# A change to a kernel

A Trainium2 kernel in Tile for eight cores. Each change is traced through the code before it is run; then its result is given, and at the end why.

## The inputs

From the reference program:

~~~python
D_MODEL = 2048
BATCH = 1
SEQ = 256
DEPTH = 2
N_MIXERS = 2
SSD_EXPAND = 2
D_INNER = SSD_EXPAND * D_MODEL
HEAD_DIM = 64
N_HEADS = D_INNER // HEAD_DIM
N_GROUPS = 8
HEADS_PER_GROUP = N_HEADS // N_GROUPS
D_STATE = 128
CONV_WIDTH = 5
CHUNK = 128
D_BC = N_GROUPS * D_STATE
D_XBC = D_INNER + 2 * D_BC
D_IN_PROJ = D_INNER + D_XBC + 2 * N_HEADS
DT_MIN = 1e-3
DT_MAX = 1e-1
A_INIT_MIN = 1.0
A_INIT_MAX = 16.0
POOL_WINDOWS = (2, 4, 8, 16)
N_POOL_GROUPS = len(POOL_WINDOWS)
POOL_GROUP_DIM = D_MODEL // N_POOL_GROUPS
D_FF = 4 * D_MODEL
DEEPNORM_ALPHA = (2.0 * DEPTH) ** 0.25
DEEPNORM_BETA = (8.0 * DEPTH) ** -0.25
LN_EPS = 1e-5
RMS_EPS = 1e-5
N_SSD_LAYERS = (DEPTH + 1) // 2
N_POOL_LAYERS = DEPTH // 2
kernel_name = "bidir_ssd_pool_hybrid_deepnorm"
~~~

The reference program's inputs, by name, type and shape, before any split over the cores:

~~~text
x: bfloat16 [1, 256, 2048]
ssd_in_proj: bfloat16 [1, 2048, 10368]
ssd_conv_w: bfloat16 [1, 5, 1, 6144]
ssd_conv_b: bfloat16 [1, 6144]
ssd_dt_bias: bfloat16 [1, 2, 64]
ssd_A_log: bfloat16 [1, 2, 64]
ssd_D: bfloat16 [1, 64]
ssd_norm_w: bfloat16 [1, 4096]
ssd_out_proj: bfloat16 [1, 4096, 2048]
pool_w: bfloat16 [1, 4, 512, 512]
pool_b: bfloat16 [1, 4, 512]
pool_scale: bfloat16 [1, 2048]
mlp_w1: bfloat16 [2, 2048, 8192]
mlp_w2: bfloat16 [2, 8192, 2048]
ln_mix_g: bfloat16 [2, 2048]
ln_mix_b: bfloat16 [2, 2048]
ln_ffn_g: bfloat16 [2, 2048]
ln_ffn_b: bfloat16 [2, 2048]
~~~

## The kernel

This version passes the check below.

~~~python
import heapq
import numpy as np
import ml_dtypes
import concourse.bass as bass
from concourse import mybir
BF = mybir.dt.bfloat16
F32 = mybir.dt.float32
ALU = mybir.AluOpType
AF = mybir.ActivationFunctionType
ET = mybir.EngineType
ALPHA = 4.0 ** 0.25
GR = [list(range(8))]
EIGHT = ("core_a", "core_b", "hbm")
FOUR = ("core_a", "core_b")
P0 = [0, 104, 192, 256]
P1 = [0, 96, 184, 256]
def input_shard_spec():
    return {
        "ssd_out_proj": (None, EIGHT, None),
        "ssd_norm_w": (None, EIGHT),
        "ssd_D": (None, EIGHT),
        "mlp_w1": (None, None, EIGHT),
        "mlp_w2": (None, EIGHT, None),
        "pool_w": (None, FOUR, "hbm", None),
        "pool_b": (None, FOUR, None),
        "pool_scale": (None, FOUR),
    }
def _tables():
    p = np.arange(128)
    com = np.zeros((128, 148), np.float32)
    for h in range(8):
        com[h, (h % 2) * 64 : (h % 2) * 64 + 64] = 1.0
        com[h, 128 + h // 2] = 1.0
    for j in range(3):
        for dh in range(16):
            com[16 * j + dh, 132 + dh] = 1.0
            com[64 + 16 * j + dh, 132 + dh] = 1.0
    nch = len(P0) - 1
    per = np.zeros((8, 128, 80 + nch * 256), np.float32)
    t = np.arange(256)
    for g in range(8):
        for d in range(2):
            for h in range(8):
                per[g, d * 64 + g * 8 + h, 32 + d * 8 + h] = 1.0
        win = (2, 4, 8, 16)[g // 2]
        lo = np.clip(t - win // 2, 0, 256)
        hi = np.clip(t - win // 2 + win, 0, 256)
        band = np.zeros((256, 256))
        for tt in range(256):
            band[lo[tt] : hi[tt], tt] = 1.0 / (hi[tt] - lo[tt])
            band[tt, tt] -= 1.0
        for c in range(nch):
            n = P0[c + 1] - P0[c]
            per[g, 0:n, 80 + c * 256 : 80 + (c + 1) * 256] = band[P0[c] : P0[c + 1], :]
    return com.astype(ml_dtypes.bfloat16), per.astype(ml_dtypes.bfloat16)
class Stream:
    def __init__(self):
        self.t, self.q, self.n = 0.0, [], 0
    def spend(self, count, cols):
        self.t += count * max(26.0, cols / 1.95)
        self.poll()
    def push(self, gen, at):
        heapq.heappush(self.q, (at, self.n, gen))
        self.n += 1
    def spawn(self, gen):
        self.step(gen)
        return gen
    def step(self, gen):
        try:
            self.push(gen, self.t + next(gen))
        except StopIteration:
            pass
    def poll(self):
        while self.q and self.q[0][0] <= self.t:
            self.step(heapq.heappop(self.q)[2])
    def until(self, done):
        while not done():
            at, _, gen = heapq.heappop(self.q)
            self.t = max(self.t, at)
            self.step(gen)
def kernel(tc, ins, outs):
    nc = tc.nc
    with tc.sbuf_pool(name="sb", bufs=1) as P, tc.psum_pool(name="ps", bufs=8) as PS:
        with tc.manual_schedule(engines={ET.PE, ET.Activation, ET.DVE}):
            _body(tc, nc, ins, outs, P, PS)
def _body(tc, nc, ins, outs, P, PS):
    V, S, G, PE = nc.vector, nc.scalar, nc.gpsimd, nc.tensor
    com_np, per_np = _tables()
    com_d = nc.inline_tensor(com_np, name="com_tab")
    per_d = nc.inline_tensor(per_np, name="per_tab")
    st = Stream()
    early = tc.sbuf_pool(name="early", bufs=1)
    EP = early.__enter__()
    def bank(dt=F32):
        return PS.tile([128, 512 if dt == F32 else 1024], dt, tag="b", name="b")
    xin = P.tile([128, 4096], BF, tag="rt", bufs=1, name="xin")[:].rearrange("p (t f) -> p t f", t=2)
    xd = ins["x"][0, :, :].rearrange("(t p) f -> p t f", p=128)
    nc.sync.dma_start(out=xin[:, :, 0:1024], in_=xd[:, :, 0:1024])
    pid_s = nc.sync.partition_id()
    pid_a = nc.scalar.partition_id()
    pid_v = nc.vector.partition_id()
    wv = ins["ssd_in_proj"][0, :, :].rearrange("(k p) f -> p k f", p=128)
    def wtile():
        return P.tile([128, 8192], BF, tag="w", bufs=8, name="w")
    wxs = wtile()
    wxs3 = wxs[:].rearrange("p (k f) -> p k f", k=16)
    for hh in range(4):
        nc.sync.dma_start(
            out=wxs3[:, hh * 4 : hh * 4 + 4, :], in_=wv[:, hh * 4 : hh * 4 + 4, bass.ds(pid_s * 512 + 4096, 512)]
        )
        if hh == 0:
            nc.sync.dma_start(out=xin[:, :, 1024:2048], in_=xd[:, :, 1024:2048])
    wz = wtile()
    wz3 = wz[:].rearrange("p (j k f) -> p j k f", j=2, k=16)
    def wz_load(jj):
        for hh in range(2):
            nc.sync.dma_start(
                out=wz3[:, jj, hh * 8 : hh * 8 + 8, :],
                in_=wv[:, hh * 8 : hh * 8 + 8, bass.ds(pid_s * 512 + jj * 256, 256)],
            )
    wz_load(0)
    cw = EP.tile([5, 768], BF, name="cw")
    cb0 = EP.tile([1, 768], BF, name="cb0")
    cwd = ins["ssd_conv_w"][0, :, 0, :]
    cbd = ins["ssd_conv_b"]
    for src, dst in ((cwd, cw), (cbd, cb0)):
        nc.scalar.dma_start(out=dst[:, 0:512], in_=src[:, bass.ds(pid_a * 512, 512)])
        nc.scalar.dma_start(out=dst[:, 512:640], in_=src[:, bass.ds(pid_a * 128 + 4096, 128)])
        nc.scalar.dma_start(out=dst[:, 640:768], in_=src[:, bass.ds(pid_a * 128 + 5120, 128)])
    pr = EP.tile([16, 128], BF, name="pr")
    G.memset(pr[:], 0.0)
    G.dma_start(out=pr[0:1, :], in_=ins["ssd_dt_bias"][:, :, :].rearrange("a d h -> a (d h)"))
    G.dma_start(out=pr[1:2, :], in_=ins["ssd_A_log"][:, :, :].rearrange("a d h -> a (d h)"))
    G.dma_start(out=pr[2:6, :], in_=ins["ssd_norm_w"][0, :].rearrange("(j c) -> j c", c=128))
    G.dma_start(out=pr[6:7, 0:8], in_=ins["ssd_D"][:, :])
    G.dma_start(out=pr[7:11, :], in_=ins["pool_b"][0, 0, :].rearrange("(j c) -> j c", c=128))
    G.dma_start(out=pr[11:15, :], in_=ins["pool_scale"][0, :].rearrange("(j c) -> j c", c=128))
    com = P.tile([128, 148], BF, name="com")
    G.dma_start(out=com[:], in_=com_d[:, :])
    e2, j4, m16 = com[:, 0:128], com[:, 128:132], com[:, 132:148]
    pt = P.tile([128, per_np.shape[2]], BF, name="pt")
    nc.scalar.dma_start(out=pt[:], in_=per_d[bass.ds(pid_a, 1), :, :].rearrange("a p f -> (a p) f"))
    selw = pt[:, 0:80]
    band = pt[:, 80:].rearrange("p (c f) -> p c f", f=256)
    lnr = EP.tile([128, 128], BF, name="lnr")
    for a, nm in enumerate(("ln_mix_g", "ln_mix_b", "ln_ffn_g", "ln_ffn_b")):
        G.dma_start(out=lnr[a * 32 : a * 32 + 32, :], in_=ins[nm][:, :].rearrange("i (k p) -> (i k) p", p=128))
    wsm = wtile()
    wdt = wsm[:, 0:2048].rearrange("p (k f) -> p k f", k=16)
    wbc = wsm[:, 2048:6144].rearrange("p (k n f) -> p k n f", k=16, n=2)
    nc.sync.dma_start(out=wdt, in_=wv[:, :, 10240:10368])
    nc.sync.dma_start(out=wbc[:, :, 0, :], in_=wv[:, :, bass.ds(pid_s * 128 + 8192, 128)])
    nc.sync.dma_start(out=wbc[:, :, 1, :], in_=wv[:, :, bass.ds(pid_s * 128 + 9216, 128)])
    wz_load(1)
    wo = wtile()
    wo3 = wo[:].rearrange("p (j f) -> p j f", j=4)
    wod = ins["ssd_out_proj"][0, :, :].rearrange("(j p) f -> p j f", p=128)
    for hh in range(4):
        nc.sync.dma_start(out=wo3[:, hh, :], in_=wod[:, hh, :])
    W1, W2, paced = [], [], []
    def pace(ins_):
        if len(paced) >= 6:
            tc.add_manual_dep(
                ins_.ins, paced[-2].ins.name,
                mybir.DependencyInfo(mybir.DependencyClass.Sync, mybir.DependencyReason.DATA), reason="paced weights",
            )
        paced.append(ins_)
    pw = P.tile([128, 2, 512], BF, name="pw")
    for i in range(2):
        for lst, nm, kk, nk in ((W1, "mlp_w1", 16, 8), (W2, "mlp_w2", 8, 4)):
            wd = ins[nm][i, :, :].rearrange("(k p) f -> p k f", p=128)
            tiles = []
            for o in range(2):
                w = wtile()
                w3 = w[:].rearrange("p (k f) -> p k f", k=nk)
                c = nk // 4
                for hh in range(4):
                    pace(
                        nc.sync.dma_start(
                            out=w3[:, hh * c : hh * c + c, :], in_=wd[:, o * nk + hh * c : o * nk + hh * c + c, :]
                        )
                    )
                tiles.append(w3)
            lst.append(tiles)
        if i == 0:
            nc.sync.dma_start(out=pw[:], in_=ins["pool_w"][0, 0, :, :].rearrange("(k p) f -> p k f", p=128))
    warm = EP.tile([128, 512], BF, name="warm")
    V.memset(warm[:], 0.0)
    ones1 = P.tile([128, 256], BF, name="ones1")
    V.memset(ones1[:], 1.0)
    onesln = P.tile([128, 128], BF, name="onesln")
    V.memset(onesln[:], 1.0 / 2048.0)
    ident = P.tile([128, 128], BF, name="ident")
    G.affine_select(
        out=ident[:], in_=ones1[:, 0:128], compare_op=ALU.is_equal, fill=0.0, base=0, pattern=[[1, 128]],
        channel_multiplier=-1,
    )
    masks = P.tile([128, 2, 128], BF, name="masks")
    G.affine_select(
        out=masks[:, 0, :], in_=warm[:, 0:128], compare_op=ALU.is_ge, fill=-1e30, base=0, pattern=[[1, 128]],
        channel_multiplier=-1,
    )
    G.affine_select(
        out=masks[:, 1, :], in_=warm[:, 0:128], compare_op=ALU.is_ge, fill=-1e30, base=0, pattern=[[-1, 128]],
        channel_multiplier=1,
    )
    onesf = P.tile([128, 128], F32, name="onesf")
    G.memset(onesf[:], 1.0)
    nhalf = P.tile([128, 1], F32, name="nhalf")
    G.memset(nhalf[:], -0.5)
    fs = EP.tile([112, 256], BF, name="fs")
    G.memset(fs[:], 1.0)
    lc = P.tile([112, 256], BF, name="lc")
    G.memset(lc[:], 1.0)
    xp = EP.tile([128, 6, 260], BF, name="xp")
    G.memset(xp[:, :, 0:2], 0.0)
    G.memset(xp[:, :, 258:260], 0.0)
    wb = bank()
    for _ in range(9):
        PE.matmul(wb[:], lhsT=warm[:, 0:128], rhs=warm[:], start=True, stop=True)
    xT = P.tile([128, 16, 256], BF, name="xT")
    for hh in range(2):
        for t in range(2):
            b = bank(BF)
            for k in range(8):
                o = hh * 1024 + k * 128
                PE.transpose(b[:, k * 128 : (k + 1) * 128], xin[:, t, o : o + 128], ident[:])
            dst = xT[:, hh * 8 : hh * 8 + 8, t * 128 : (t + 1) * 128]
            (V.tensor_copy if t == 0 else S.copy)(dst, b[:].rearrange("p (k f) -> p k f", k=8))
    act = P.tile([128, 6, 256], BF, name="act")
    xsb = [bank() for _ in range(4)]
    def xs_mm(k0, k1):
        for k in range(k0, k1):
            for j in range(4):
                PE.matmul(
                    xsb[j][:, 0:256], lhsT=wxs3[:, k, j * 128 : (j + 1) * 128], rhs=xT[:, k, :],
                    start=k == 0, stop=k == 15,
                )
    xs_mm(0, 12)
    pc = bank(BF)
    for j in range(6):
        PE.transpose(pc[:, j * 8 : j * 8 + 5], cw[0:5, j * 128 : (j + 1) * 128], ident[0:5, 0:5])
    PE.transpose(pc[:, 64:80], pr[0:16, :], ident[0:16, 0:16])
    pcol = P.tile([128, 80], F32, name="pcol")
    V.tensor_copy(
        pcol[:, 0:48].rearrange("p (j k) -> p j k", k=8)[:, :, 0:5],
        pc[:, 0:48].rearrange("p (j k) -> p j k", k=8)[:, :, 0:5],
    )
    V.tensor_copy(pcol[:, 64:80], pc[:, 64:80])
    dtb, alog, normw, dcol = pcol[:, 64:65], pcol[:, 65:66], pcol[:, 66:70], pcol[:, 70:71]
    pbc, psc = pcol[:, 71:75], pcol[:, 75:79]
    nega = P.tile([128, 1], F32, name="nega")
    S.activation(out=nega[:], in_=alog, func=AF.Exp)
    V.tensor_scalar(out=nega[:], in0=nega[:], scalar1=-1.0, scalar2=None, op0=ALU.mult)
    dm = EP.tile([8, 4], BF, name="dm")
    V.tensor_scalar(out=dm[:], in0=j4[0:8, :], scalar1=dcol[0:8, :], scalar2=None, op0=ALU.mult)
    pbh = P.tile([128, 4], F32, name="pbh")
    V.scalar_tensor_tensor(out=pbh[:], in0=pbc, scalar=0.5, in1=psc, op0=ALU.mult, op1=ALU.mult)
    diag = EP.tile([128, 6, 5, 128], BF, name="diag")
    for j in range(6):
        for k in range(5):
            (V if j < 4 else G).tensor_scalar(
                out=diag[:, j, k, :], in0=ident[:], scalar1=pcol[:, j * 8 + k : j * 8 + k + 1], scalar2=0.5,
                op0=ALU.mult, op1=ALU.mult,
            )
    hbias = EP.tile([1, 768], BF, name="hbias")
    V.tensor_scalar(out=hbias[:], in0=cb0[:], scalar1=0.5, scalar2=None, op0=ALU.mult)
    m16f = EP.tile([112, 16], F32, name="m16f")
    V.tensor_copy(m16f[:], m16[0:112, :])
    xs_mm(12, 16)
    for j in range(4):
        (S.copy if j % 2 == 0 else V.tensor_copy)(xp[:, j, 2:258], xsb[j][:, 0:256])
    zs = P.tile([128, 4, 256], BF, name="zs")
    zw = P.tile([128, 4, 256], BF, name="zw")
    def z_mm(j, c0, c1):
        b = bank()
        cs, n = slice(c0 * 128, c1 * 128), (c1 - c0) * 128
        for k in range(16):
            PE.matmul(
                b[:, 0:n], lhsT=wz3[:, j // 2, k, (j % 2) * 128 : (j % 2) * 128 + 128], rhs=xT[:, k, cs],
                start=k == 0, stop=k == 15,
            )
        st.spend(16, n)
        th = P.tile([128, 256], BF, tag="zth", bufs=2, name="zth")
        S.activation(out=th[:, 0:n], in_=b[:, 0:n], func=AF.Tanh, scale=0.5)
        V.scalar_tensor_tensor(out=zs[:, j, cs], in0=th[:, 0:n], scalar=1.0, in1=b[:, 0:n], op0=ALU.add, op1=ALU.mult)
        V.tensor_scalar(out=zw[:, j, cs], in0=zs[:, j, cs], scalar1=normw[:, j : j + 1], scalar2=None, op0=ALU.mult)
    z_mm(0, 0, 2)
    z_mm(1, 0, 2)
    dps = bank()
    for k in range(16):
        PE.matmul(dps[:, 0:256], lhsT=wdt[:, k, :], rhs=xT[:, k, :], start=k == 0, stop=k == 15)
    def f32t(name):
        return EP.tile([128, 256], F32, name=name)
    ab, dt = f32t("ab"), f32t("dt")
    S.activation(out=ab[:], in_=dps[:, 0:256], func=AF.Abs, bias=dtb)
    V.tensor_scalar(out=dt[:], in0=dps[:, 0:256], scalar1=dtb, scalar2=0.0, op0=ALU.add, op1=ALU.max)
    S.activation(out=ab[:], in_=ab[:], func=AF.Exp, scale=-1.0)
    S.activation(out=ab[:], in_=ab[:], func=AF.Ln, bias=1.0)
    V.tensor_tensor(out=dt[:], in0=dt[:], in1=ab[:], op=ALU.add)
    da, fc, lnd = f32t("da"), f32t("fc"), f32t("lnd")
    V.tensor_scalar(out=lnd[:], in0=dt[:], scalar1=1e-38, scalar2=None, op0=ALU.max)
    S.activation(out=lnd[:], in_=lnd[:], func=AF.Ln)
    V.tensor_scalar(out=da[:], in0=dt[:], scalar1=nega[:], scalar2=None, op0=ALU.mult)
    V.tensor_tensor_scan(out=fc[:], data0=ones1[:], data1=da[:], initial=0.0, op0=ALU.mult, op1=ALU.add)
    tot = EP.tile([128, 1], F32, name="tot")
    V.tensor_copy(tot[64:128, :], fc[64:128, 255:256])
    V.tensor_tensor(out=fc[64:128, :], in0=da[64:128, :], in1=fc[64:128, :], op=ALU.subtract)
    V.tensor_scalar(out=fc[64:128, :], in0=fc[64:128, :], scalar1=tot[64:128, :], scalar2=None, op0=ALU.add)
    V.tensor_tensor(out=lnd[:], in0=lnd[:], in1=fc[:], op=ALU.subtract)
    splits = []
    for src in (fc, lnd):
        his = []
        for j in range(3):
            h = EP.tile([128, 256], BF, tag="split", bufs=6, name="split")
            V.tensor_copy(h[:], src[:])
            if j < 2:
                V.tensor_tensor(out=src[:], in0=src[:], in1=h[:], op=ALU.subtract)
            his.append(h)
        splits.append(his)
    bb = bank()
    for n in range(2):
        for k in range(16):
            PE.matmul(bb[:, n * 256 : (n + 1) * 256], lhsT=wbc[:, k, n, :], rhs=xT[:, k, :], start=k == 0, stop=k == 15)
    S.copy(xp[:, 4:6, 2:258], bb[:].rearrange("p (n f) -> p n f", n=2))
    def conv(js):
        cb = bank()
        for n, j in enumerate(js):
            o = cb[:, n * 256 : (n + 1) * 256]
            PE.matmul(o, lhsT=hbias[:, j * 128 : (j + 1) * 128], rhs=ones1[0:1, :], start=True, stop=False)
            for k in range(5):
                PE.matmul(o, lhsT=diag[:, j, k, :], rhs=xp[:, j, k : k + 256], start=False, stop=k == 4)
        th = EP.tile([128, 512], BF, tag="th", bufs=2, name="th")
        S.activation(out=th[:], in_=cb[:], func=AF.Tanh)
        V.scalar_tensor_tensor(
            out=act[:, js[0] : js[0] + 2, :].rearrange("p n f -> p (n f)"), in0=th[:], scalar=1.0, in1=cb[:],
            op0=ALU.add, op1=ALU.mult,
        )
    conv((0, 1))
    conv((2, 3))
    conv((4, 5))
    dpd = bank()
    PE.matmul(dpd[:, 0:4], lhsT=e2[0:8, :], rhs=dm[:], start=True, stop=True)
    dexp = P.tile([128, 4], F32, name="dexp")
    V.tensor_copy(dexp[:], dpd[:, 0:4])
    fps = bank()
    for j in range(3):
        o = 32 - 16 * j
        PE.matmul(fps[0:48, 0:256], lhsT=selw[:, o : o + 48], rhs=splits[0][j][:], start=j == 0, stop=j == 2)
    for j in range(3):
        o = 32 - 16 * j
        PE.matmul(fps[64:112, 256:512], lhsT=selw[:, o : o + 48], rhs=splits[1][j][:], start=j == 0, stop=j == 2)
    V.tensor_copy(fs[0:48, :], fps[0:48, 0:256])
    S.copy(lc[64:112, :], fps[64:112, 256:512])
    rt = P.tile([128, 4096], BF, tag="rt", bufs=1, name="rt")[0:112, :].rearrange("p (d f) -> p d f", d=16)
    for dh in (0, 1, 2, 3, 8, 9, 10, 11, 4, 5, 6, 7, 12, 13, 14, 15):
        V.tensor_scalar(out=rt[:, dh, :], in0=fs[:], scalar1=m16f[:, dh : dh + 1], scalar2=None, op0=ALU.mult)
    xr = P.tile([128, 2, 512], BF, name="xr")
    xps = bank(BF)
    for s in range(2):
        for j in range(4):
            PE.transpose(xps[:, s * 512 + j * 128 : s * 512 + (j + 1) * 128], act[:, j, s * 128 : (s + 1) * 128], ident[:])
    S.copy(xr[:].rearrange("p s f -> p (s f)"), xps[:])
    gps = bank()
    for s in range(2):
        PE.matmul(
            gps[:, s * 256 : (s + 1) * 256], lhsT=act[:, 4, s * 128 : (s + 1) * 128], rhs=act[:, 5, :],
            start=True, stop=True,
        )
    gs = P.tile([128, 2, 256], BF, name="gs")
    S.copy(gs[:].rearrange("p s f -> p (s f)"), gps[:])
    lnp = bank(BF)
    PE.transpose(lnp[:, 0:128], lnr[:], ident[:])
    lnc = P.tile([128, 4, 2, 16], F32, name="lnc")
    V.tensor_copy(lnc[:].rearrange("p a i k -> p (a i k)"), lnp[:, 0:128])
    early.__exit__(None, None, None)
    late = tc.sbuf_pool(name="late", bufs=1, reuse_waits="tile")
    LP = late.__enter__()
    def decay(d, s, c, hg):
        b = bank()
        v = b[:].rearrange("p (h m) -> p h m", h=4)
        dh = d * 8 + hg * 4
        PE.matmul(
            v, lhsT=lc[:, s * 128 : (s + 1) * 128], rhs=rt[:, dh : dh + 4, c * 128 : (c + 1) * 128],
            start=True, stop=s != c,
        )
        if s == c:
            PE.matmul(
                v, lhsT=ident[:], rhs=masks[:, d : d + 1, :].to_broadcast([128, 4, 128]), start=False, stop=True
            )
        e = P.tile([128, 4, 128], BF, tag="e", bufs=8, name="e")
        S.activation(out=e[:].rearrange("p h m -> p (h m)"), in_=b[:], func=AF.Exp)
        return e
    def gmul(e, s, c):
        V.tensor_tensor(
            out=e[:], in0=e[:], in1=gs[:, s : s + 1, c * 128 : (c + 1) * 128].to_broadcast([128, 4, 128]), op=ALU.mult
        )
    def decays(c):
        wd, wf = [], []
        for hg in range(2):
            ef = decay(0, c, c, hg)
            eb = decay(1, c, c, hg)
            eo = decay(c ^ 1, c ^ 1, c, hg)
            V.tensor_tensor(out=ef[:], in0=ef[:], in1=eb[:], op=ALU.add)
            gmul(ef, c, c)
            gmul(eo, c ^ 1, c)
            wd.append(ef)
            wf.append(eo)
        st.spend(10, 512)
        return wd, wf
    gy = P.tile([128, 4, 256], BF, name="gy")
    rs = P.tile([128, 256], F32, name="rs")
    rdone, rstart = [], {}
    def y_mm(c, ws):
        wd, wf = ws
        b = bank()
        for j in range(4):
            for hh in range(2):
                h = 2 * j + hh
                o = b[hh * 64 : hh * 64 + 64, j * 128 : (j + 1) * 128]
                PE.matmul(
                    o, lhsT=xr[:, c, h * 64 : (h + 1) * 64], rhs=wd[h // 4][:, h % 4, :], start=True, stop=False,
                    skip_group_check=True,
                )
                PE.matmul(
                    o, lhsT=xr[:, c ^ 1, h * 64 : (h + 1) * 64], rhs=wf[h // 4][:, h % 4, :], start=False, stop=True,
                    skip_group_check=True,
                )
        st.spend(16, 128)
        cs = slice(c * 128, (c + 1) * 128)
        yd = P.tile([128, 4, 128], BF, tag="yt", bufs=2, name="yd")
        for j in range(4):
            V.scalar_tensor_tensor(
                out=yd[:, j, :], in0=act[:, j, cs], scalar=dexp[:, j : j + 1], in1=b[:, j * 128 : (j + 1) * 128],
                op0=ALU.mult, op1=ALU.add,
            )
        V.tensor_tensor(out=gy[:, :, cs], in0=yd[:], in1=zw[:, :, cs], op=ALU.mult)
        V.tensor_tensor(out=yd[:], in0=yd[:], in1=zs[:, :, cs], op=ALU.mult)
        sq = P.tile([128, 4, 128], BF, tag="yt", bufs=2, name="sq")
        S.activation(out=sq[:], in_=yd[:], func=AF.Square)
        return sq
    def rms(c, sq):
        b = bank()
        for j in range(4):
            PE.matmul(b[:, 0:1], lhsT=sq[:, j, :], rhs=ones1[:, 0:1], start=j == 0, stop=j == 3)
        ms = P.tile([128, 1], F32, tag="ms", bufs=2, name="ms")
        V.tensor_scalar(out=ms[:], in0=b[:, 0:1], scalar1=1.0 / 512, scalar2=4e-5, op0=ALU.mult, op1=ALU.add)
        G.tensor_tensor(out=ms[:], in0=ms[:], in1=nhalf[:, 0:1], op=ALU.pow)
        dg = P.tile([128, 128], F32, tag="dg", bufs=1, name="dg")
        V.tensor_scalar(out=dg[:], in0=ident[:], scalar1=ms[:], scalar2=None, op0=ALU.mult)
        yield 1500
        b = bank()
        PE.matmul(b[:, 0:128], lhsT=onesf[:], rhs=dg[:], start=True, stop=True)
        S.copy(rs[:, c * 128 : (c + 1) * 128], b[:, 0:128])
        rdone.append(c)
    def exchange(dst, src, **kw):
        with tc.collective(replica_groups=GR, shared_outs=[dst], sems=1) as cc:
            inc = cc.remote_dma_broadcast_einops(dst, src, remote_sem=cc.sems[0], **kw)
            cc.wait_inc(cc.sems[0], inc, acquire=[dst])
    A2A = dict(rearrange="R p S f -> S p R f")
    def newpart(tk):
        return LP.tile([128, 8, 16, tk], BF, tag="part", bufs=2, name="part")
    def scatter(part, tk):
        recv = LP.tile([128, 8, 16 * tk], BF, tag="recv", bufs=2, name="recv")
        exchange(recv[:], part[:].rearrange("p s d t -> p s (d t)"), **A2A)
        return recv
    def reduce8(recv, tk):
        b = bank()
        F = 16 * tk
        for r in range(8):
            PE.matmul(b[:, 0:F], lhsT=ident[:], rhs=recv[:, r, :], start=r == 0, stop=r == 7)
        st.spend(8, F)
        return b
    def bc_t(ap, tk):
        return ap.unsqueeze(1).to_broadcast([128, 16, tk])
    def bc_d(ap, tk):
        return ap.unsqueeze(2).to_broadcast([128, 16, tk])
    def norm(b, res, tk, a, i, own):
        F = 16 * tk
        u = LP.tile([128, 16, tk], F32, tag="u", bufs=2, name="u")
        shp = dict(k=2) if len(res.shape) == 4 else None
        uo = u[:].rearrange("p (r k) t -> p r k t", k=2) if shp else u[:]
        bi = b[:, 0:F].rearrange("p (r k t) -> p r k t", k=2, t=tk) if shp else b[:, 0:F].rearrange("p (d t) -> p d t", t=tk)
        V.scalar_tensor_tensor(out=uo, in0=res, scalar=ALPHA, in1=bi, op0=ALU.mult, op1=ALU.add)
        us = LP.tile([128, 2, 16, tk], BF, tag="us", bufs=1, name="us")
        S.activation(out=us[:, 1, :, :], in_=u[:], func=AF.Square)
        V.tensor_copy(us[:, 0, :, :], u[:])
        yield 1400
        sp = bank()
        for d in range(16):
            PE.matmul(sp[:, 0 : 2 * tk], lhsT=onesln[:], rhs=us[:, :, d, :], start=d == 0, stop=d == 15)
        st.spend(16, 2 * tk)
        mv = LP.tile([128, tk], F32, tag="mv", bufs=2, name="mv")
        V.tensor_copy(mv[:], sp[:, 0:tk])
        vr = LP.tile([128, tk], F32, tag="vr", bufs=2, name="vr")
        S.activation(out=vr[:], in_=sp[:, 0:tk], func=AF.Square)
        V.tensor_tensor(out=vr[:], in0=sp[:, tk : 2 * tk], in1=vr[:], op=ALU.subtract)
        V.tensor_scalar(out=vr[:], in0=vr[:], scalar1=0.0, scalar2=1e-5, op0=ALU.max, op1=ALU.add)
        S.activation(out=vr[:], in_=vr[:], func=AF.Sqrt)
        V.tensor_tensor(out=u[:], in0=u[:], in1=bc_t(mv[:], tk), op=ALU.subtract)
        V.tensor_tensor(out=u[:], in0=u[:], in1=bc_d(lnc[:, a, i, :], tk), op=ALU.mult)
        V.reciprocal(vr[:], vr[:])
        V.tensor_tensor(out=u[:], in0=u[:], in1=bc_t(vr[:], tk), op=ALU.mult)
        V.tensor_tensor(out=own[:], in0=u[:], in1=bc_d(lnc[:, a + 1, i, :], tk), op=ALU.add)
    def newown(tk):
        return LP.tile([128, 16, tk], BF, tag="own", bufs=4, name="own")
    def gather(own, tk):
        every = LP.tile([128, 8, 16, tk], BF, tag="every", bufs=2, name="every")
        exchange(every[:], own[:], repeat="R p d t -> S p R d t")
        return every
    RSW, AGW = 3000, 4800
    np_ = len(P0) - 1
    ev = {}
    own1 = {}
    def chain_mix0(i, part, a, tk):
        recv = scatter(part, tk)
        yield RSW
        b = reduce8(recv, tk)
        own = newown(tk)
        yield from norm(b, xT[:, :, bass.ds(pid_v * tk + a, tk)], tk, 0, 0, own)
        own1[0, i] = own
        e = gather(own, tk)
        yield AGW
        ev[0, i] = e
    def mlp(L, i, n, tk):
        every = ev[L, i]
        hT = LP.tile([128, 8, n], BF, tag="hT", bufs=2, name="hT")
        for mm in range(2):
            b = bank()
            for m in range(4):
                mf = (mm * 4 + m) * 128
                for k in range(16):
                    PE.matmul(
                        b[:, m * n : (m + 1) * n], lhsT=W1[L][k // 8][:, k % 8, mf : mf + 128],
                        rhs=every[:, :, k, :], start=k == 0, stop=k == 15,
                    )
                st.spend(16, n)
            r = LP.tile([128, 4 * n], BF, tag="r", bufs=2, name="r")
            S.activation(out=r[:], in_=b[:, 0 : 4 * n], func=AF.Relu)
            V.tensor_tensor(
                out=hT[:, mm * 4 : mm * 4 + 4, :].rearrange("p m f -> p (m f)"), in0=r[:], in1=r[:], op=ALU.mult
            )
        part = newpart(tk)
        for d4 in range(4):
            b = bank()
            for q in range(4):
                d = d4 * 4 + q
                for m in range(8):
                    PE.matmul(
                        b[:, q * n : (q + 1) * n], lhsT=W2[L][m // 4][:, m % 4, d * 128 : (d + 1) * 128],
                        rhs=hT[:, m, :], start=m == 0, stop=m == 7,
                    )
                st.spend(8, n)
            (S.copy if d4 % 2 == 0 else V.tensor_copy)(
                part[:, :, d4 * 4 : d4 * 4 + 4, :].rearrange("p s d t -> p d s t"),
                b[:, 0 : 4 * n].rearrange("p (d s t) -> p d s t", d=4, s=8),
            )
        return part
    def out_proj(a, n, tk, sq):
        part = newpart(tk)
        c = (a + n - 1) // 128
        for d4 in range(4):
            b = bank()
            for q in range(4):
                d = d4 * 4 + q
                if q == 2 and c not in rstart:
                    rstart[c] = st.spawn(rms(c, sq))
                for j in range(4):
                    PE.matmul(
                        b[:, q * n : (q + 1) * n], lhsT=wo3[:, j, d * 128 : (d + 1) * 128], rhs=gy[:, j, a : a + n],
                        start=j == 0, stop=j == 3,
                    )
                st.spend(4, n)
            if d4 == 0:
                st.until(lambda: c in rdone)
            V.tensor_tensor(
                out=part[:, :, d4 * 4 : d4 * 4 + 4, :].rearrange("p s d t -> p d s t"),
                in0=b[:, 0 : 4 * n].rearrange("p (d s t) -> p d s t", d=4, s=8),
                in1=rs[:, a : a + n].rearrange("p (s t) -> p s t", s=8).unsqueeze(1).to_broadcast([128, 4, 8, tk]),
                op=ALU.mult,
            )
        return part
    def span(B, i):
        return B[i], B[i + 1] - B[i], (B[i + 1] - B[i]) // 8
    ws = decays(0)
    z_mm(2, 0, 1)
    z_mm(3, 0, 1)
    sq = y_mm(0, ws)
    z_mm(2, 1, 2)
    rstart[0] = st.spawn(rms(0, sq))
    a, n, tk = span(P0, 0)
    assert n <= 128
    part = out_proj(a, n, tk, sq)
    st.spawn(chain_mix0(0, part, a, tk))
    ws = decays(1)
    z_mm(3, 1, 2)
    sq = y_mm(1, ws)
    for i in range(1, np_):
        a, n, tk = span(P0, i)
        part = out_proj(a, n, tk, sq)
        st.spawn(chain_mix0(i, part, a, tk))
    xc = LP.tile([128, 2, 256], BF, name="xc")
    qb = {}
    def chain_pool(i, part, a, tk):
        n = 8 * tk
        recv = scatter(part, tk)
        yield RSW
        b = reduce8(recv, tk)
        own = newown(tk)
        yield from norm(b, own1[0, i][:], tk, 2, 0, own)
        rc = LP.tile([128, 8, 2, tk], BF, tag="recv", bufs=2, name="rc")
        exchange(rc[:].rearrange("p r k t -> p r (k t)"), own[:].rearrange("p (s k) t -> p s (k t)", k=2), **A2A)
        yield 3900
        V.tensor_copy(xc[:, :, a : a + n].rearrange("p k (r t) -> p r k t", r=8), rc[:])
        b = bank()
        for k in range(2):
            PE.matmul(b[0:n, :], lhsT=xc[:, k, a : a + n], rhs=pw[:, k, :], start=k == 0, stop=k == 1)
        st.spend(2, 512)
        q = LP.tile([128, 512], BF, tag="qb", bufs=2, name="qb")
        qb[i] = q
        S.copy(q[0:n, :], b[0:n, :])
        b0, n1, tk1 = span(P1, i)
        p2 = LP.tile([128, 8, 6, tk1], BF, tag="part", bufs=2, name="p2")
        V.tensor_copy(p2[:, :, 4:6, :], xc[:, :, b0 : b0 + n1].rearrange("p k (s t) -> p s k t", s=8))
        yield 1100
        b = bank()
        chs = [c for c in (i - 1, i) if c >= 0]
        for o in range(4):
            for c in chs:
                nc_ = P0[c + 1] - P0[c]
                PE.matmul(
                    b[:, o * n1 : (o + 1) * n1], lhsT=qb[c][0:nc_, o * 128 : (o + 1) * 128],
                    rhs=band[0:nc_, c, b0 : b0 + n1], start=c == chs[0], stop=c == chs[-1],
                )
        st.spend(4 * len(chs), n1)
        for o in range(4):
            src = b[:, o * n1 : (o + 1) * n1].rearrange("p (s t) -> p s t", s=8)
            if o % 2 == 0:
                S.activation(
                    out=p2[:, :, o, :], in_=src, func=AF.Identity, scale=psc[:, o : o + 1], bias=pbh[:, o : o + 1]
                )
            else:
                V.tensor_scalar(
                    out=p2[:, :, o, :], in0=src, scalar1=psc[:, o : o + 1], scalar2=pbh[:, o : o + 1],
                    op0=ALU.mult, op1=ALU.add,
                )
        r2 = LP.tile([128, 8, 6, tk1], BF, tag="recv", bufs=2, name="r2")
        exchange(r2[:].rearrange("p r k t -> p r (k t)"), p2[:].rearrange("p s k t -> p s (k t)"), **A2A)
        yield 2600
        b = bank()
        F = 16 * tk1
        rv = r2[:].rearrange("p (g h) k t -> p g h k t", h=2)
        for h in range(2):
            PE.matmul(
                b[:, 0:F].rearrange("p (g o t) -> p g o t", g=4, o=4), lhsT=ident[:], rhs=rv[:, :, h, 0:4, :],
                start=h == 0, stop=h == 1,
            )
        st.spend(2, F)
        own = newown(tk1)
        yield from norm(b, r2[:, :, 4:6, :], tk1, 0, 1, own)
        own1[1, i] = own
        e = gather(own, tk1)
        yield AGW
        ev[1, i] = e
    for i in range(np_):
        a, n, tk = span(P0, i)
        st.until(lambda: (0, i) in ev)
        part = mlp(0, i, n, tk)
        st.spawn(chain_pool(i, part, a, tk))
    left = [np_]
    def own2t(w, h2, tk):
        ot = LP.tile([16, 1024], BF, tag="recv", bufs=2, name="ot")
        return ot[0:tk, :], w[0:tk, :].rearrange("p (r f) -> p r f", r=8)
    def chain_out(i, part, a, tk):
        n = 8 * tk
        recv = scatter(part, tk)
        yield RSW
        b = reduce8(recv, tk)
        own = newown(tk)
        yield from norm(b, own1[1, i][:], tk, 2, 1, own)
        for h2 in range(2):
            w = wtile()
            ot, ob = own2t(w, h2, tk)
            for hh in range(2):
                b = bank(BF)
                for q in range(4):
                    PE.transpose(b[0:tk, q * 128 : (q + 1) * 128], own[:, h2 * 8 + hh * 4 + q, :], ident[:])
                (S.copy if hh % 2 == 0 else V.tensor_copy)(ot[:, hh * 512 : (hh + 1) * 512], b[0:tk, 0:512])
            st.spend(8, 128)
            exchange(ob, ot, repeat="R p f -> S p R f")
            (nc.sync if h2 == 0 else nc.scalar).dma_start(
                out=outs[0][0, a : a + n, h2 * 1024 : (h2 + 1) * 1024].rearrange("(r t) f -> t r f", t=tk), in_=ob
            )
        left[0] -= 1
    for i in range(np_):
        a, n, tk = span(P1, i)
        st.until(lambda: (1, i) in ev)
        part = mlp(1, i, n, tk)
        st.spawn(chain_out(i, part, a, tk))
    st.until(lambda: left[0] == 0)
    late.__exit__(None, None, None)
~~~

## The check

Each version is built for the chip and then run in the instruction-level simulator with its race detector on. The run must end, and the outputs must be finite and agree with the reference within bounds. A version can fail by a data race, a semaphore race, a deadlock, NaN or inf, wrong values, a read of memory that it has not written, or a refusal by the build. The simulator fills memory that was never written with NaN and refuses most reads of bytes that still belong to an earlier tile. Tile gives a tile its slot at its first write; tiles of one tag take their slots in the order in which the code first writes them, while other ready work may be reordered; a deadlock over slots is found when the kernel is built. The race detector takes semaphore waits and drains, with what follows from them, as order. Queue order serves between TensorE's matmuls and transposes, except in the row-tile case below; on another engine it does not order a compute instruction's write after an earlier compute instruction's read, whatever the distance. It also counts as data races, when nothing orders them, two engines on one PSUM bank and 32-partition quadrant, reads included; two matmuls from different row tiles of one tiling mode into one bank and quadrant; and two Pool instructions in which different Q7 cores both read or both write the same 16 partitions, the cores being counted from each operand's start partition. A wait on an engine's compute instruction covers its earlier compute instructions. Most reads of SBUF or PSUM bytes last written under another tensor's name are refused, padding included.

## Change 1, to the kernel above

~~~diff
--- before.py
+++ after.py
@@ -93,9 +93,30 @@
     EP = early.__enter__()
     def bank(dt=F32):
         return PS.tile([128, 512 if dt == F32 else 1024], dt, tag="b", name="b")
+    warm = EP.tile([128, 512], BF, name="warm")
+    V.memset(warm[:], 0.0)
+    ones1 = P.tile([128, 256], BF, name="ones1")
+    V.memset(ones1[:], 1.0)
+    onesln = P.tile([128, 128], BF, name="onesln")
+    V.memset(onesln[:], 1.0 / 2048.0)
+    ident = P.tile([128, 128], BF, name="ident")
+    G.affine_select(
+        out=ident[:], in_=ones1[:, 0:128], compare_op=ALU.is_equal, fill=0.0, base=0, pattern=[[1, 128]],
+        channel_multiplier=-1,
+    )
+    masks = P.tile([128, 2, 128], BF, name="masks")
+    G.affine_select(
+        out=masks[:, 0, :], in_=warm[:, 0:128], compare_op=ALU.is_ge, fill=-1e30, base=0, pattern=[[1, 128]],
+        channel_multiplier=-1,
+    )
+    G.affine_select(
+        out=masks[:, 1, :], in_=warm[:, 0:128], compare_op=ALU.is_ge, fill=-1e30, base=0, pattern=[[-1, 128]],
+        channel_multiplier=1,
+    )
     xin = P.tile([128, 4096], BF, tag="rt", bufs=1, name="xin")[:].rearrange("p (t f) -> p t f", t=2)
     xd = ins["x"][0, :, :].rearrange("(t p) f -> p t f", p=128)
     nc.sync.dma_start(out=xin[:, :, 0:1024], in_=xd[:, :, 0:1024])
+    nc.sync.dma_start(out=xin[:, :, 1024:2048], in_=xd[:, :, 1024:2048])
     pid_s = nc.sync.partition_id()
     pid_a = nc.scalar.partition_id()
     pid_v = nc.vector.partition_id()
@@ -108,8 +129,6 @@
         nc.sync.dma_start(
             out=wxs3[:, hh * 4 : hh * 4 + 4, :], in_=wv[:, hh * 4 : hh * 4 + 4, bass.ds(pid_s * 512 + 4096, 512)]
         )
-        if hh == 0:
-            nc.sync.dma_start(out=xin[:, :, 1024:2048], in_=xd[:, :, 1024:2048])
     wz = wtile()
     wz3 = wz[:].rearrange("p (j k f) -> p j k f", j=2, k=16)
     def wz_load(jj):
@@ -127,6 +146,8 @@
         nc.scalar.dma_start(out=dst[:, 0:512], in_=src[:, bass.ds(pid_a * 512, 512)])
         nc.scalar.dma_start(out=dst[:, 512:640], in_=src[:, bass.ds(pid_a * 128 + 4096, 128)])
         nc.scalar.dma_start(out=dst[:, 640:768], in_=src[:, bass.ds(pid_a * 128 + 5120, 128)])
+    com = P.tile([128, 148], BF, name="com")
+    G.dma_start(out=com[:], in_=com_d[:, :])
     pr = EP.tile([16, 128], BF, name="pr")
     G.memset(pr[:], 0.0)
     G.dma_start(out=pr[0:1, :], in_=ins["ssd_dt_bias"][:, :, :].rearrange("a d h -> a (d h)"))
@@ -135,8 +156,6 @@
     G.dma_start(out=pr[6:7, 0:8], in_=ins["ssd_D"][:, :])
     G.dma_start(out=pr[7:11, :], in_=ins["pool_b"][0, 0, :].rearrange("(j c) -> j c", c=128))
     G.dma_start(out=pr[11:15, :], in_=ins["pool_scale"][0, :].rearrange("(j c) -> j c", c=128))
-    com = P.tile([128, 148], BF, name="com")
-    G.dma_start(out=com[:], in_=com_d[:, :])
     e2, j4, m16 = com[:, 0:128], com[:, 128:132], com[:, 132:148]
     pt = P.tile([128, per_np.shape[2]], BF, name="pt")
     nc.scalar.dma_start(out=pt[:], in_=per_d[bass.ds(pid_a, 1), :, :].rearrange("a p f -> (a p) f"))
@@ -184,26 +203,6 @@
             lst.append(tiles)
         if i == 0:
             nc.sync.dma_start(out=pw[:], in_=ins["pool_w"][0, 0, :, :].rearrange("(k p) f -> p k f", p=128))
-    warm = EP.tile([128, 512], BF, name="warm")
-    V.memset(warm[:], 0.0)
-    ones1 = P.tile([128, 256], BF, name="ones1")
-    V.memset(ones1[:], 1.0)
-    onesln = P.tile([128, 128], BF, name="onesln")
-    V.memset(onesln[:], 1.0 / 2048.0)
-    ident = P.tile([128, 128], BF, name="ident")
-    G.affine_select(
-        out=ident[:], in_=ones1[:, 0:128], compare_op=ALU.is_equal, fill=0.0, base=0, pattern=[[1, 128]],
-        channel_multiplier=-1,
-    )
-    masks = P.tile([128, 2, 128], BF, name="masks")
-    G.affine_select(
-        out=masks[:, 0, :], in_=warm[:, 0:128], compare_op=ALU.is_ge, fill=-1e30, base=0, pattern=[[1, 128]],
-        channel_multiplier=-1,
-    )
-    G.affine_select(
-        out=masks[:, 1, :], in_=warm[:, 0:128], compare_op=ALU.is_ge, fill=-1e30, base=0, pattern=[[-1, 128]],
-        channel_multiplier=1,
-    )
     onesf = P.tile([128, 128], F32, name="onesf")
     G.memset(onesf[:], 1.0)
     nhalf = P.tile([128, 1], F32, name="nhalf")
@@ -215,6 +214,13 @@
     xp = EP.tile([128, 6, 260], BF, name="xp")
     G.memset(xp[:, :, 0:2], 0.0)
     G.memset(xp[:, :, 258:260], 0.0)
+    m16f = EP.tile([112, 16], F32, name="m16f")
+    V.tensor_copy(m16f[:], m16[0:112, :])
+    mm16 = EP.tile([112, 16, 128], BF, name="mm16")
+    for dh in range(16):
+        G.tensor_scalar(
+            out=mm16[:, dh, :], in0=ones1[0:112, 0:128], scalar1=m16f[:, dh : dh + 1], scalar2=None, op0=ALU.mult
+        )
     wb = bank()
     for _ in range(9):
         PE.matmul(wb[:], lhsT=warm[:, 0:128], rhs=warm[:], start=True, stop=True)
@@ -256,17 +262,22 @@
     V.tensor_scalar(out=dm[:], in0=j4[0:8, :], scalar1=dcol[0:8, :], scalar2=None, op0=ALU.mult)
     pbh = P.tile([128, 4], F32, name="pbh")
     V.scalar_tensor_tensor(out=pbh[:], in0=pbc, scalar=0.5, in1=psc, op0=ALU.mult, op1=ALU.mult)
+    dpd = bank()
+    PE.matmul(dpd[:, 0:4], lhsT=e2[0:8, :], rhs=dm[:], start=True, stop=True)
+    dexp = P.tile([128, 4], F32, name="dexp")
+    V.tensor_copy(dexp[:], dpd[:, 0:4])
     diag = EP.tile([128, 6, 5, 128], BF, name="diag")
+    ddiag = P.tile([128, 4, 128], BF, name="ddiag")
     for j in range(6):
         for k in range(5):
             (V if j < 4 else G).tensor_scalar(
                 out=diag[:, j, k, :], in0=ident[:], scalar1=pcol[:, j * 8 + k : j * 8 + k + 1], scalar2=0.5,
                 op0=ALU.mult, op1=ALU.mult,
             )
+    for j in range(4):
+        G.tensor_scalar(out=ddiag[:, j, :], in0=ident[:], scalar1=dexp[:, j : j + 1], scalar2=None, op0=ALU.mult)
     hbias = EP.tile([1, 768], BF, name="hbias")
     V.tensor_scalar(out=hbias[:], in0=cb0[:], scalar1=0.5, scalar2=None, op0=ALU.mult)
-    m16f = EP.tile([112, 16], F32, name="m16f")
-    V.tensor_copy(m16f[:], m16[0:112, :])
     xs_mm(12, 16)
     for j in range(4):
         (S.copy if j % 2 == 0 else V.tensor_copy)(xp[:, j, 2:258], xsb[j][:, 0:256])
@@ -286,7 +297,6 @@
         V.scalar_tensor_tensor(out=zs[:, j, cs], in0=th[:, 0:n], scalar=1.0, in1=b[:, 0:n], op0=ALU.add, op1=ALU.mult)
         V.tensor_scalar(out=zw[:, j, cs], in0=zs[:, j, cs], scalar1=normw[:, j : j + 1], scalar2=None, op0=ALU.mult)
     z_mm(0, 0, 2)
-    z_mm(1, 0, 2)
     dps = bank()
     for k in range(16):
         PE.matmul(dps[:, 0:256], lhsT=wdt[:, k, :], rhs=xT[:, k, :], start=k == 0, stop=k == 15)
@@ -309,15 +319,16 @@
     V.tensor_scalar(out=fc[64:128, :], in0=fc[64:128, :], scalar1=tot[64:128, :], scalar2=None, op0=ALU.add)
     V.tensor_tensor(out=lnd[:], in0=lnd[:], in1=fc[:], op=ALU.subtract)
     splits = []
-    for src in (fc, lnd):
+    for E, src in ((V, fc), (G, lnd)):
         his = []
         for j in range(3):
             h = EP.tile([128, 256], BF, tag="split", bufs=6, name="split")
-            V.tensor_copy(h[:], src[:])
+            E.tensor_copy(h[:], src[:])
             if j < 2:
-                V.tensor_tensor(out=src[:], in0=src[:], in1=h[:], op=ALU.subtract)
+                E.tensor_tensor(out=src[:], in0=src[:], in1=h[:], op=ALU.subtract)
             his.append(h)
         splits.append(his)
+    z_mm(1, 0, 2)
     bb = bank()
     for n in range(2):
         for k in range(16):
@@ -338,11 +349,6 @@
         )
     conv((0, 1))
     conv((2, 3))
-    conv((4, 5))
-    dpd = bank()
-    PE.matmul(dpd[:, 0:4], lhsT=e2[0:8, :], rhs=dm[:], start=True, stop=True)
-    dexp = P.tile([128, 4], F32, name="dexp")
-    V.tensor_copy(dexp[:], dpd[:, 0:4])
     fps = bank()
     for j in range(3):
         o = 32 - 16 * j
@@ -353,8 +359,14 @@
     V.tensor_copy(fs[0:48, :], fps[0:48, 0:256])
     S.copy(lc[64:112, :], fps[64:112, 256:512])
     rt = P.tile([128, 4096], BF, tag="rt", bufs=1, name="rt")[0:112, :].rearrange("p (d f) -> p d f", d=16)
-    for dh in (0, 1, 2, 3, 8, 9, 10, 11, 4, 5, 6, 7, 12, 13, 14, 15):
-        V.tensor_scalar(out=rt[:, dh, :], in0=fs[:], scalar1=m16f[:, dh : dh + 1], scalar2=None, op0=ALU.mult)
+    def rbuild(c):
+        cs = slice(c * 128, (c + 1) * 128)
+        V.tensor_tensor(
+            out=rt[:, :, cs], in0=fs[:, cs].unsqueeze(1).to_broadcast([112, 16, 128]), in1=mm16[:], op=ALU.mult
+        )
+    rbuild(0)
+    conv((4, 5))
+    rbuild(1)
     xr = P.tile([128, 2, 512], BF, name="xr")
     xps = bank(BF)
     for s in range(2):
@@ -388,7 +400,7 @@
             PE.matmul(
                 v, lhsT=ident[:], rhs=masks[:, d : d + 1, :].to_broadcast([128, 4, 128]), start=False, stop=True
             )
-        e = P.tile([128, 4, 128], BF, tag="e", bufs=8, name="e")
+        e = P.tile([128, 4, 128], BF, tag="e", bufs=7, name="e")
         S.activation(out=e[:].rearrange("p h m -> p (h m)"), in_=b[:], func=AF.Exp)
         return e
     def gmul(e, s, c):
@@ -414,28 +426,28 @@
     def y_mm(c, ws):
         wd, wf = ws
         b = bank()
+        cs = slice(c * 128, (c + 1) * 128)
         for j in range(4):
+            PE.matmul(
+                b[:, j * 128 : (j + 1) * 128], lhsT=ddiag[:, j, :], rhs=act[:, j, cs], start=True, stop=False,
+                skip_group_check=True,
+            )
             for hh in range(2):
                 h = 2 * j + hh
                 o = b[hh * 64 : hh * 64 + 64, j * 128 : (j + 1) * 128]
                 PE.matmul(
-                    o, lhsT=xr[:, c, h * 64 : (h + 1) * 64], rhs=wd[h // 4][:, h % 4, :], start=True, stop=False,
+                    o, lhsT=xr[:, c, h * 64 : (h + 1) * 64], rhs=wd[h // 4][:, h % 4, :], start=False, stop=False,
                     skip_group_check=True,
                 )
                 PE.matmul(
                     o, lhsT=xr[:, c ^ 1, h * 64 : (h + 1) * 64], rhs=wf[h // 4][:, h % 4, :], start=False, stop=True,
                     skip_group_check=True,
                 )
-        st.spend(16, 128)
-        cs = slice(c * 128, (c + 1) * 128)
+        st.spend(20, 128)
+        b4 = b[:].rearrange("p (j f) -> p j f", j=4)
+        V.tensor_tensor(out=gy[:, :, cs], in0=b4, in1=zw[:, :, cs], op=ALU.mult)
         yd = P.tile([128, 4, 128], BF, tag="yt", bufs=2, name="yd")
-        for j in range(4):
-            V.scalar_tensor_tensor(
-                out=yd[:, j, :], in0=act[:, j, cs], scalar=dexp[:, j : j + 1], in1=b[:, j * 128 : (j + 1) * 128],
-                op0=ALU.mult, op1=ALU.add,
-            )
-        V.tensor_tensor(out=gy[:, :, cs], in0=yd[:], in1=zw[:, :, cs], op=ALU.mult)
-        V.tensor_tensor(out=yd[:], in0=yd[:], in1=zs[:, :, cs], op=ALU.mult)
+        V.tensor_tensor(out=yd[:], in0=b4, in1=zs[:, :, cs], op=ALU.mult)
         sq = P.tile([128, 4, 128], BF, tag="yt", bufs=2, name="sq")
         S.activation(out=sq[:], in_=yd[:], func=AF.Square)
         return sq
@@ -482,10 +494,10 @@
         uo = u[:].rearrange("p (r k) t -> p r k t", k=2) if shp else u[:]
         bi = b[:, 0:F].rearrange("p (r k t) -> p r k t", k=2, t=tk) if shp else b[:, 0:F].rearrange("p (d t) -> p d t", t=tk)
         V.scalar_tensor_tensor(out=uo, in0=res, scalar=ALPHA, in1=bi, op0=ALU.mult, op1=ALU.add)
-        us = LP.tile([128, 2, 16, tk], BF, tag="us", bufs=1, name="us")
+        us = LP.tile([128, 2, 16, tk], BF, tag="us", bufs=2, name="us")
         S.activation(out=us[:, 1, :, :], in_=u[:], func=AF.Square)
         V.tensor_copy(us[:, 0, :, :], u[:])
-        yield 1400
+        yield 1500
         sp = bank()
         for d in range(16):
             PE.matmul(sp[:, 0 : 2 * tk], lhsT=onesln[:], rhs=us[:, :, d, :], start=d == 0, stop=d == 15)
@@ -508,7 +520,7 @@
         every = LP.tile([128, 8, 16, tk], BF, tag="every", bufs=2, name="every")
         exchange(every[:], own[:], repeat="R p d t -> S p R d t")
         return every
-    RSW, AGW = 3000, 4800
+    RSW, AGW = 3500, 5200
     np_ = len(P0) - 1
     ev = {}
     own1 = {}
@@ -599,7 +611,8 @@
         a, n, tk = span(P0, i)
         part = out_proj(a, n, tk, sq)
         st.spawn(chain_mix0(i, part, a, tk))
-    xc = LP.tile([128, 2, 256], BF, name="xc")
+    blk = P.tile([128, 4096], BF, tag="rt", bufs=1, name="blk")
+    xc = blk[:, 0:512].rearrange("p (k f) -> p k f", k=2)
     qb = {}
     def chain_pool(i, part, a, tk):
         n = 8 * tk
@@ -610,13 +623,13 @@
         yield from norm(b, own1[0, i][:], tk, 2, 0, own)
         rc = LP.tile([128, 8, 2, tk], BF, tag="recv", bufs=2, name="rc")
         exchange(rc[:].rearrange("p r k t -> p r (k t)"), own[:].rearrange("p (s k) t -> p s (k t)", k=2), **A2A)
-        yield 3900
+        yield 4500
         V.tensor_copy(xc[:, :, a : a + n].rearrange("p k (r t) -> p r k t", r=8), rc[:])
         b = bank()
         for k in range(2):
             PE.matmul(b[0:n, :], lhsT=xc[:, k, a : a + n], rhs=pw[:, k, :], start=k == 0, stop=k == 1)
         st.spend(2, 512)
-        q = LP.tile([128, 512], BF, tag="qb", bufs=2, name="qb")
+        q = blk[:, 512 + 512 * i : 1024 + 512 * i]
         qb[i] = q
         S.copy(q[0:n, :], b[0:n, :])
         b0, n1, tk1 = span(P1, i)
@@ -646,7 +659,7 @@
                 )
         r2 = LP.tile([128, 8, 6, tk1], BF, tag="recv", bufs=2, name="r2")
         exchange(r2[:].rearrange("p r k t -> p r (k t)"), p2[:].rearrange("p s k t -> p s (k t)"), **A2A)
-        yield 2600
+        yield 2900
         b = bank()
         F = 16 * tk1
         rv = r2[:].rearrange("p (g h) k t -> p g h k t", h=2)
@@ -678,6 +691,7 @@
         b = reduce8(recv, tk)
         own = newown(tk)
         yield from norm(b, own1[1, i][:], tk, 2, 1, own)
+        yield 3100
         for h2 in range(2):
             w = wtile()
             ot, ob = own2t(w, h2, tk)
~~~

### Trace

Step 1. The hunks, in order.
- `warm`, `ones1`, `onesln`, `ident`, `masks` move to the front. The names and shapes stay the same.
- The second half of the `xin` load moves ahead of the weights, on the same sync queue.
- The load of `com` moves ahead of `pr`.
- `m16f` moves earlier. New `mm16` [112,16,128] is in the early pool, written by 16 Pool `tensor_scalar`.
- `dpd`/`dexp` move earlier. New `ddiag` [128,4,128] is in P, written by Pool.
- `z_mm(1, 0, 2)` goes after the splits, and the `lnd` splits go to Pool.
- `rt` is built by two `rbuild` calls, with `conv((4, 5))` between them.
- Tag `e` goes from 8 to 7 buffers.
- `y_mm` adds the D term by matmul, and VectorE reads PSUM directly.
- `us` goes from 1 to 2. Yields change (1500, 3500, 5200, 4500, 2900), plus a new `yield 3100`.
- `xc` and `qb` become parts of `blk`, third tile of tag `rt`.

Step 2. Moved constants. `ident` is read from `ones1`, which VectorE memsets first, and `masks` from `warm`, likewise. Every later reader stays later. The `com` DMA depends on nothing that VectorE issues after the `m16f` copy, so that copy, now ahead of the `xT` copies on VectorE, waits only on a DMA. There is no cycle.

Step 3. `mm16`. Does every byte get written? dh 0..15 cover 128 columns each on partitions 0 to 111. `m16f` comes from `com[0:112, 132:148]`, fully loaded by DMA. The Pool operands all start at partition 0 and are in SBUF, so core k stays on its own 16 partitions. The values are 0 or 1, exact in bf16.

Step 4. Space, in bytes per partition, small tiles padded to 32.
- P before: `rt` 8192, `w` 131072, `com` 320, `pt` 1696, `pw` 2048, constants `ones1` to `nhalf` 2080, `lc` 512, `xT` 8192, `act` 3072, `pcol`+`nega`+`pbh` 384, `zs`+`zw` 4096, `zth` 1024, `dexp` 32, `xr` 2048, `gs` 1024, `lnc` 512, `e` 8192, `gy` 2048, `rs` 1024, `yt` 2048, `ms` 64, `dg` 512. The sum is 180192.
- `ddiag` adds 1024 and `e` gives back 1024, so P is unchanged.
- Early before: 27840; `mm16` adds 4096, giving 31936. P plus early is 212128.
- Late after: `part` 6656, `recv` 6656, `u` 1664, `us` 1664, `mv`+`vr` 256, `own` 1664, `every` 6656, `hT` 3328, `r` 1664, giving 30208. Before it was 30208 − 832 + 1024 + 2048 = 32448, so P plus late was 212640.
The new peak 212128 is under both about 208 KiB (the Trainium skill's SBUF size section) and the passing version's own peak. It fits.

Step 5. `dpd` early. PE runs 12 k-steps of xs, the `pc` transposes, then `dpd`, which waits for `dm`. VectorE order is pcol, `nega`, `dm`, `pbh`, `dexp`; `nega` needs one ScalarE Exp whose input is pcol. Nothing there waits on later PE work. Banks live when `dpd` is written: four `xsb` and `dpd`, five of eight, since `dm` comes after the copies that read `pc`. `ddiag` on Pool reads `dexp` and `ident`, both SBUF.

Step 6. Splits on Pool. First trip: copy `lnd` to h, then `lnd = lnd - h` in place. Could the subtract overwrite `lnd` while the copy still reads it? Queue order does not cover that, but the subtract reads h, which the copy writes, so its wait on the copy covers the read too. The second trip's copy reads `lnd` after the subtract; the third has no subtract. Six `split` slots serve six tiles, so none is reused. `lnd - fc` on VectorE precedes the in-place changes to `fc`. The operands are SBUF only.

Step 7. `rbuild`. For c=0 the output is [112,16,128], in0 is `fs` broadcast with step 0, and in1 is `mm16`; both SBUF inputs start at partition 0. `fs` rows 48 to 111 are the 1.0 from the memset. Two calls write columns 0 to 127 and 128 to 255 of each dh, and `decay` reads only `rt[:, dh:dh+4, c*128:...]`, so all read bytes have been written. The `rt` slot comes from `xin`, whose last readers are early transposes. `conv((4, 5))` still precedes `xps` and `gps`; its bias, `diag` and `xp` are ready earlier.

Step 8. `y_mm` accumulation. j=0: the D matmul with `start=True` writes 128 partitions of columns 0 to 127, after clearing the bank's bits. Then hh=0 adds two products on partitions 0 to 63 and hh=1 two on 64 to 127, all `start=False`, onto set bits. j=1 clears the bits of the whole bank: does this spoil j=0? The Trainium skill's PSUM page says only bits are cleared, not data, and j=0 receives no more matmuls. The same holds at j=3. All these matmuls contract 128 rows, so they are one row tile, and TensorE queue order serves. The value is `dexp[m]*act[m,t]`; `dexp` is a bf16 D picked by 0/1 tables, so bf16 `ddiag` is exact.

Step 9. Reading `b4`. `gy` and `yd` each take one PSUM input and one SBUF input, within VectorE's limit, and write bf16 to SBUF. Only VectorE reads the bank, after the last matmul. Shapes [128,4,128] agree.

Step 10. `e` with 7. decays(0) first-writes six tiles, all read by the end of `y_mm(0)`; decays(1) comes after that in program order. No slot waits on a later instruction.

Step 11. `blk`. Its first write is the `xc` copy in chain_pool(0), after all `decay` matmuls in program order, so `rt` can be released. ScalarE writes q at columns 512 + 512i, up to 2048 of 4096; it first waits for the PE product, issued after the last `rt` read. Reads: i=0 reads xc 0..96 with 0..104 written; i=1 reads 96..184 with 192 written; i=2 reads 184..256. Band reads use q of i−1 and i, rows 0..nc_, all written under `blk`.

Step 12. Do the new yields break the two-slot tags? By hand, `step` takes `self.t` before `next`. chain_mix0(0) starts near 15.4k, and its `ev` comes at about 26.4k. mlp(0,0) runs from 27.7k to 43.5k, with chains 1 and 2 inside; `every` for chunk 2 waits for mlp(0,0)'s reads, which PE reaches without it. chain_pool(0): recv to 47k, `rc` 48.5k to 53k, `r2` 54.5k to 57.4k. `recv` of chain 1 is issued near 57k, two live. Middle: chain 2's recv at 67.2k and `r2` of chain 1 at 67.6k, again two, both read near 70.6k before `rc` of chain 2. `part` never holds more than an mlp part and one `p2`.

Step 13. `yield 3100`. chain_out(0) starts near 82k and writes its `ot` near 90k; `r2` of chain 2 was read by then, and chain_out(1)'s recv comes near 95k. For `own`, the longest set is three tiles, such as q1, q2, o0, within the four slots. The fifth and sixth `w` tiles of chain_out(2) follow mlp(1,2), the last reader of any weights in tag `w`. Nothing cycles.

Step 14. Weighing. No fault was found. The riskiest new access is the shared bank in `y_mm`, with full-width start and half-width accumulation; it is closed by `start=False` on all later products of each j, issued before the next j's start. Next is `blk` over `rt`, closed by its first write coming after the last `decay`. The forecast is a pass, with residual doubt on slot order and the tight SBUF total.

Verdict before the run: it passes the check (chance of passing: 87 in 100).

### Result

The version passed the check.

## Why change 1 passed

A near version deadlocked:

~~~text
concourse.bass_interp.DeadlockException: Deadlock detected!
Tile us_2371 (needed by I-2372, InstActivation from kernel.py::498) is waiting for a slot of tag 'us' (without tag= or offset=, a tile's tag is its name) of pool 'late' (bufs=1); all of that tag's slots are held by us_2365.
If the tiles on a line above must be live at the same time, raise bufs= for their tag or give some of them another tag.
Core 0, ins I-2375, InstActivation from kernel.py::551 deadlocked waiting for instruction I-2372, InstActivation from kernel.py::498 to start in instruction I-2375
[cut]
~~~

From that version to this one:

~~~diff
--- before.py
+++ after.py
@@ -495,5 +495,5 @@
         bi = b[:, 0:F].rearrange("p (r k t) -> p r k t", k=2, t=tk) if shp else b[:, 0:F].rearrange("p (d t) -> p d t", t=tk)
         V.scalar_tensor_tensor(out=uo, in0=res, scalar=ALPHA, in1=bi, op0=ALU.mult, op1=ALU.add)
-        us = LP.tile([128, 2, 16, tk], BF, tag="us", bufs=1, name="us")
+        us = LP.tile([128, 2, 16, tk], BF, tag="us", bufs=2, name="us")
         S.activation(out=us[:, 1, :, :], in_=u[:], func=AF.Square)
         V.tensor_copy(us[:, 0, :, :], u[:])
@@ -612,5 +612,6 @@
         part = out_proj(a, n, tk, sq)
         st.spawn(chain_mix0(i, part, a, tk))
-    xc = LP.tile([128, 2, 256], BF, name="xc")
+    blk = P.tile([128, 4096], BF, tag="rt", bufs=1, name="blk")
+    xc = blk[:, 0:512].rearrange("p (k f) -> p k f", k=2)
     qb = {}
     def chain_pool(i, part, a, tk):
@@ -629,5 +630,5 @@
             PE.matmul(b[0:n, :], lhsT=xc[:, k, a : a + n], rhs=pw[:, k, :], start=k == 0, stop=k == 1)
         st.spend(2, 512)
-        q = LP.tile([128, 512], BF, tag="qb", bufs=2, name="qb")
+        q = blk[:, 512 + 512 * i : 1024 + 512 * i]
         qb[i] = q
         S.copy(q[0:n, :], b[0:n, :])
~~~

The break point is the `us` tag. In `norm`, the ScalarE Square first-writes a `us` tile, `yield 1500` follows, and the 16 `sp` matmuls that free it are issued only when the chain is stepped again. Two norms can meet. By the trace's clock, the recv of `chain_pool(2)` and `r2` of `chain_pool(1)` are both read near 70.6k; the `st.spend` between a `reduce8` and its `norm` also polls, so one chain can run inside another. That pair is likely; the message names no chain.

With one slot, the near version's I-2372 (Square) waits for us_2365. I-2375, the Relu in `mlp`, waits for I-2372 on ScalarE. The matmuls that would release us_2365 likely stand on PE behind the second norm's own `sp` matmuls, which need I-2372: `step` takes `self.t` before `next`, so the outer chain, which writes its `us` second, falls due first. That part of the message is cut. `bufs=2` gives the second Square its own slot.

The rule comes from the message and the task's slot rule: a slot is held until its readers are done, while the manually scheduled engines keep code order.

The passing kernel also has `bufs=1`; its shorter waits (3000, 3900, 2600, 1400) kept the norms apart there.

`blk` pays for the slot. With `xc` and `qb` in `late`, P plus late would be 212640 + 832 = 213472 bytes, above about 212,800; with them in the dead `rt` tile it is 210400. That refusal is not run.

On a chip. No chip run of this version is shown, and a pass in the simulator leaves that open.

The trace in hindsight. The forecast was right. No single step decided it; steps 4, 8, 11 and 12 closed the larger risks. Recounted and found right: P 180192, early 31936, late 30208, and the clock up to the end of `mlp(0,0)` at 43.5k. Some later times are too low. In step 12, chain 2's recv goes out near 67.7k and `r2` of chain 1 near 68.5k, and they are read at about 71.2k and 71.7k, the second inside the first's `spend` poll. In step 13, `chain_out(0)` starts near 83.2k, writes its `ot` near 92k, and chain_out(1)'s recv comes near 97.4k. What those steps conclude for `recv` still holds.

Step 12 is incomplete. It lists `recv` and `part`, and step 13 `own`, but none tests `us`, though "both read near 70.6k" already places two norms together. Step 1 notes "`us` goes from 1 to 2" and no step asks why.

The result settles the doubt on "slot order and the tight SBUF total" in the builder and simulator only.

To carry over. When waits between interleaved chains are retuned in a manually ordered Tile kernel, count for every tag how many chains can stand between a tile's first write and its last read, including chains stepped inside a `spend` poll. A tag whose count exceeds its `bufs` can deadlock at build.
